# A change to a kernel

A Trainium2 kernel in raw Bass. Each change is traced through the code before it is run; then its result is given, and at the end why.

## The inputs

From the reference program:

~~~python
D_MODEL = 1024
BATCH = 1
SEQ = 128
DEPTH = 2
DEC_BATCH = 1
DEC_SEQ = 128
PAST_LEN = 128
GRID_W = 64
ROPE_THETA = 10000.0
BLOCK_Q = 128
WINDOW = 128
HD = 64
H_A = 8
NOPE_A = 64
ROPE_A = 32
V_A = 64
Q_LORA = 256
KV_LORA = 128
H_B = 8
KVH_B = 2
H_C = 16
KVH_C = 4
AB_IN = Q_LORA + KV_LORA + ROPE_A + H_B * HD + 2 * KVH_B * HD
AB_OUT = H_A * V_A + H_B * HD
C_IN = H_C * HD + 2 * KVH_C * HD
C_OUT = H_C * HD
N_EXPERTS = 16
N_GROUPS = 4
EXPERTS_PER_GROUP = N_EXPERTS // N_GROUPS
TOP_K = 2
D_EXPERT = 512
ALPHA = (2 * DEPTH) ** 0.25
BETA = (8 * DEPTH) ** -0.25
N_EVEN = (DEPTH + 1) // 2
N_ODD = DEPTH // 2
NEG_INF = -1e30
EPS = 1e-6
kernel_name = "hybrid_mla_swa_gqa_moe_diffusion_step"
~~~

The reference program's inputs, by name, type and shape:

~~~text
x_prompt: float32 [1, 128, 1024]
x_sample: float32 [1, 128, 1024]
c: float32 [1, 1024]
cache_mla_ckv: float32 [1, 1, 128, 128]
cache_mla_kpe: float32 [1, 1, 128, 32]
cache_swa_k: float32 [1, 1, 128, 2, 64]
cache_swa_v: float32 [1, 1, 128, 2, 64]
cache_gqa_k: float32 [1, 1, 128, 4, 64]
cache_gqa_v: float32 [1, 1, 128, 4, 64]
c_ctx: float32 [1024]
w_mod: float32 [2, 1024, 6144]
b_mod: float32 [2, 6144]
ln_g: float32 [2, 2, 1024]
ln_b: float32 [2, 2, 1024]
w_in_ab: float32 [1, 1024, 1184]
mla_q_norm: float32 [1, 256]
mla_w_uq: float32 [1, 256, 768]
mla_kv_norm: float32 [1, 128]
mla_w_ukv: float32 [1, 128, 1024]
swa_sink: float32 [1, 8]
w_out_ab: float32 [1, 1024, 1024]
w_in_c: float32 [1, 1024, 1536]
gqa_q_norm: float32 [1, 64]
gqa_k_norm: float32 [1, 64]
w_out_c: float32 [1, 1024, 1024]
router_w: float32 [1024, 16]
router_bias: float32 [16]
exp_w_gate: float32 [2, 16, 1024, 512]
exp_w_up: float32 [2, 16, 1024, 512]
exp_w_down: float32 [2, 16, 512, 1024]
~~~

## The kernel

This version passes the check below. Parts that the changes do not touch are left out, as marked.

~~~python
from contextlib import ExitStack
import numpy as np
import concourse.bass as bass
from concourse import mybir
F32 = mybir.dt.float32
I32 = mybir.dt.int32
ALU = mybir.AluOpType
ACT = mybir.ActivationFunctionType
AX = mybir.AxisListType
P = 128
G = 2
D = 1024
KD = D // P
# ... lines 14 to 32 left out
N_EXP, N_GRP, PER_GRP, F_EXP = 16, 4, 4, 512
# ... lines 34 to 37 left out
HALF = 512
BLK = 4096
RING = 10
C_ID, C_TRI, C_ONE, C_SEL, C_BIAS, C_IOTA, C_PRIO, C_LOW, C_COSA, C_SINA, C_COSB, C_SINB = (
# ... lines 42 to 45 left out
N_MOD = 6 * D // HALF
# ... lines 47 to 76 left out
def plan_blocks():
    order = [("mod", 0, c) for c in MOD_PIECES[0]] + [("win", 0, b) for b in range(3)]
    order += [("mod", 0, c) for c in MOD_PIECES[1]] + [("wout", 0, 1), ("lora", 0, 0)]
    order += [("mod", 0, c) for c in MOD_PIECES[2]] + [("wout", 0, 0)] + [("mod", 1, c) for c in MOD_PIECES[0]]
    order += expert_blocks(0)
    order += [("win", 1, b) for b in range(len(WIN[1]))] + [("mod", 1, c) for p in (1, 2) for c in MOD_PIECES[p]]
# ... lines 83 to 85 left out
def plan_slots(order):
    held = [("wout", 0, 1), ("lora", 0, 0), ("wout", 0, 0)]
    last_mod = order.index(("mod", 1, 3))
    freed = [b for b in order[:last_mod + 1] if b not in held] + held + order[last_mod + 1:]
    slot_of, slot, uses, total, earlier, landed = {}, [], [0] * RING, [0] * RING, [], []
# ... lines 91 to 100 left out
def attention_units(layer):
# ... lines 102 to 105 left out
    for g in range(G):
        for kv in range(KVH_B if layer == 0 else KVH_C):
            add("gqa", g, kv)
    if layer == 0:
        for g in range(G):
            for quad in range(2):
                add("mla", g, quad)
    return units
def attention_steps(layer):
    make = {0: [("qa", 0), ("kn", 0, 0)], 1: [("va", 0), ("qaT", 0)], 2: [("qa", 1), ("kn", 1, 0)],
# ... lines 116 to 122 stand in the diff
    n = len(attention_units(layer))
    steps = [("S", 0), ("S", 1)]
    steps.append(("mc" if layer else "me", 0))
    for u in range(n):
        steps.append(("T", u))
        steps += between[layer].get(u, [])
        if u > 0:
            steps.append(("Y", u - 1))
        steps.append(("V", u))
# ... lines 132 to 138 stand in the diff
    return [base + 2 * kv + heads[i] // 2 for i in range(0, len(heads), 2)]
class Turns:
    def __init__(self):
        self.count = [0] * 8
        self.at = {}
    def use(self, key, bank, n=1):
        assert key not in self.at
        self.at[key] = (bank, self.count[bank])
        self.count[bank] += n
def plan_turns():
    t = Turns()
    t.use(("mod", 0, 0), 7)
    t.use(("lnT",), 5)
    t.use(("modT", 0, 0), 6)
    for l in range(DEPTH):
        for s in range(2):
            for g in range(G):
                for q in range(2):
                    t.use(("hT", l, s, g, q), 2 * g + q)
            if s == 0:
                if l == 0:
                    for b in range(len(WIN[l])):
                        for g in range(G):
                            t.use(("z", l, b, g), (2 * b + g) % 4)
                    t.use(("mod", l, 1), 3)
                else:
                    for g in range(G):
                        for b in range(len(WIN[l])):
                            t.use(("z", l, b, g), b)
                if l == 0:
                    for g in range(G):
                        t.use(("qT", 0, g, 0), 4 + g)
                    t.use(("kT", 0, 0), 6)
                    t.use(("qlatT",), 7)
                    t.use(("ckvT",), 4)
                    t.use(("krT",), 5)
                else:
                    for g in range(G):
                        for j in range(2):
                            t.use(("qT", 1, g, j), (4 if g == 0 else 2) + j)
                        t.use(("kT", 1, g), 6 if g == 0 else 2)
                for g in range(G):
                    for hf in range(2):
                        t.use(("y", l, 0, g, hf), 2 * g + hf)
                for step in attention_steps(l):
                    name, u = step[:2]
                    if name == "S":
                        t.use(("S", l, u), 4 + u % 2)
                    elif name == "T":
                        t.use(("T", l, u), 6)
                    elif name == "V":
                        t.use(("O", l, u), 7)
                    elif name == "kn":
                        t.use(step, 6 if step[1:] == (2, 1) else 7)
                    elif name in ("qa", "qaT"):
                        t.use(step, 6 if name == "qa" else 7)
                    elif name == "va":
                        t.use(step, 6)
# ... lines 197 to 203 stand in the diff
                t.use(("logits", l), 0)
                for g in range(G):
                    for q in range(2):
                        t.use(("hr", l, g, q), (1, 2, 3, 1)[2 * g + q])
                t.use(("pos", l), 7)
                t.use(("all", l), 7)
                if l == 0:
                    t.use(("modT", 1, 0), 6)
                for a in range(2):
                    t.use(("gu", l, a), 4 + a, N_PAIR)
                    t.use(("xe", l, a), a, N_PAIR)
                    t.use(("ye", l, a), 7 - 5 * a, N_PAIR - a)
# ... lines 216 to 222 stand in the diff
                for i, (g, hf) in enumerate(((0, 0), (0, 1), (1, 0), (1, 1))):
                    t.use(("y", l, 1, g, hf), (3, 0, 1, 2)[i])
            for i, key in enumerate([(0, 0), (1, 0), (0, 1), (1, 1)]):
                t.use(("ln", l, s) + key, (7, 4, 6, 5)[i])
    return t.at
# ... lines 228 to 236 left out
def hybrid_backbone(nc, i_, o_):
# ... lines 238 to 242 left out
    slot, earlier, landed = plan_slots(order)
    lora_n = index[("lora", 0, 0)]
    expert_rows = [nc.dram_tensor(f"expert_rows{l}", (2 * N_AWAY * SLOTS, D), F32, kind="Internal").ap()
                   for l in range(DEPTH)]
    row_pairs = [r.rearrange("(q p) c -> q p c", p=P) for r in expert_rows]
    with ExitStack() as ctx:
        def sb(name, cols, dt=F32):
            return ctx.enter_context(nc.sbuf_tensor(name, [P, cols], dt))
# ... lines 251 to 253 left out
        x = sb("x", G * D)[:].rearrange("p (g d) -> p g d", g=G)
        rows = sb("rows", HALF)
        mods = [sb(f"mod{l}", HALF) for l in range(DEPTH)]
# ... lines 257 to 271 left out
        bnmv = sb("bnmv", G * 2)[:].rearrange("p (g s) -> p g s", g=G)
# ... lines 273 to 290 left out
        cmax = sb("cmax", 1)
# ... lines 292 to 300 left out
        bank = [ctx.enter_context(nc.psum_tensor(f"bank{b}", [P, HALF], F32)) for b in range(8)]
# ... lines 302 to 328 left out
        s_xn = sem("normalised_x_ready")
        s_ab = sem("modulation_columns_ready")
# ... lines 331 to 347 left out
        ident = cst(C_ID, P)
        tri = cst(C_TRI, P)
        ones = cst(C_ONE, P)
        def ar(off, n):
            return arena[:, off:off + n]
        hT = ar(0, G * D).rearrange("p (g k t) -> p g k t", g=G, k=KD)
        xn = ar(2048, G * D).rearrange("p (g d) -> p g d", g=G)
        hr = ar(2048, G * D).rearrange("p (g d) -> p g d", g=G)
        xn_odd = ar(4096, G * D).rearrange("p (g d) -> p g d", g=G)
        gcopy = ar(0, G * D).rearrange("p (g d) -> p g d", g=G)
        z = {0: ar(4096, G * AB_IN).rearrange("p (g c) -> p g c", g=G),
             1: ar(4096, G * C_IN).rearrange("p (g c) -> p g c", g=G)}
        rope_cos, rope_sin = ar(1024, 1280), ar(2304, 1280)
        qTc = ar(0, 2048).rearrange("p (g j t) -> p g j t", g=G, j=8)
# ... lines 362 to 367 stand in the diff
        kbT = ar(o0 + 2304, 384)
        cache_vb, cache_kb, cache_c = ar(o0 + 2688, 128), ar(o0 + 2816, 128), ar(o0 + 2944, 160)
        qa = ar(o0 + 2816, 384).rearrange("p (h c) -> p h c", h=4)
        qa_cos, qa_sin = z[0][:, 0, 0:128], z[0][:, 0, 128:256]
        o1 = 4096 + G * C_IN
        kcT = ar(o1, 768).rearrange("p (j t) -> p j t", j=2)
        cache_kc, cache_vc = ar(o1 + 768, 256), ar(o1 + 1024, 256)
        oT_odd = [ar(o1 + 1280 + 256 * b, 256) for b in range(2)]
        sq = ar(2048, 1280).rearrange("p (h c) -> p h c", c=HD)
        odd_cos, odd_sin = ar(4096, HALF), ar(4608, HALF)
        rk_gt, rk_eq = ar(9216, 128), ar(9344, 128)
        sp_in, sp_at, sp_eq = (ar(9472 + 32 * i, 32).rearrange("p (g e) -> p g e", g=G)[:, :, 0:2 * N_AWAY]
                               for i in range(3))
        ov_w = [ar(5504 + 1024 * b, 1024) for b in range(2)]
        oh = [ar(HALF * b, HALF).rearrange("p (g c) -> p g c", g=G) for b in range(3)]
        xeT = [ar(4096 + D * b, D) for b in range(3)]
        ye_sb = ar(7168, D)
        e_sb, hid, t_sb = (ar(8192 + 256 * i, 256) for i in range(3))
        hp = ar(8960, 768)
        oh_ov = xeT[1][:, 0:384].rearrange("p (g c) -> p g c", g=G)
        ye_ov = ye_sb[:, HALF:D]
        ye_end = xeT[2]
        ohT = ar(4096, HALF)
# ... lines 391 to 401 left out
        def full(key, e=None):
            b, t = turn[key]
            return filled[b], (t + 1 if e is None else e + (t + 1))
        def saved(key, e=None):
            b, t = turn[key]
            return drained[b], (t + 1 if e is None else e + (t + 1))
        def room(eng, key, e=None):
            b, t = turn[key]
            if e is not None:
                eng.wait_ge(drained[b], e + t)
            elif t > 0:
                eng.wait_ge(drained[b], t)
        def root(key):
            return ROOTS.index(key) + 1
        def fill(key):
            return filled[turn[key][0]], 1
        def drain(key):
# ... lines 419 to 424 stand in the diff
        w_in = {0: i_["w_in_ab"][0].rearrange("(k p) c -> p k c", p=P),
                1: i_["w_in_c"][0].rearrange("(k p) c -> p k c", p=P)}
        w_out = {0: i_["w_out_ab"][0].rearrange("(k p) c -> p k c", p=P),
                 1: i_["w_out_c"][0].rearrange("(k p) c -> p k c", p=P)}
# ... lines 429 to 436 left out
        def kTa(group, b):
            return ar(HALF * b, HALF) if group % 2 == 0 else z[0][:, b, Z_QB:Z_KB]
        qTa = [v.rearrange("p (h t) -> p h t", h=4) for v in (ar(1024, HALF), block_ap(lora_n)[:, 2560:3072])]
        va = [ar(1536, HALF), block_ap(lora_n)[:, 3072:3584]]
# ... lines 441 to 448 left out
        def _(sp):
            def load_block(n):
# ... lines 451 to 454 left out
                if kind == "mod":
# ... lines 456 to 486 left out
            def overflow(l):
# ... lines 488 to 490 left out
                with sp.If(most > SLOTS):
                    with sp.Fori(0, N_EXP) as e:
                        with sp.Fori(0, N_CHUNKS - 1) as c:
                            q = (e * (N_CHUNKS - 1) + c) * 12
                            for p in range(12):
# ... lines 496 to 498 left out
                                else:
                                    a = w_down_k[e + l * N_EXP, p - 8, :, 0:HALF]
                                    b = w_down_k[e + l * N_EXP, p - 8, :, HALF:D]
                                sp.dma_start(ov_w[p % 2][:, 0:HALF], a).then_inc(o[f"piece{p % 2}"], 16)
                                sp.dma_start(ov_w[p % 2][:, HALF:D], b).then_inc(o[f"piece{p % 2}"], 16)
# ... lines 504 to 533 left out
            for g, name in enumerate(("y_prompt", "y_sample")):
                for hf in range(2):
# ... lines 536 to 539 left out
                    cols = slice(hf * HALF, (hf + 1) * HALF)
                    sp.dma_start(o_[name][0][:, cols], x[:, g, cols]).then_inc(s_out, 16)
            sp.wait_ge(s_out, 16 * 10)
        @block.tensor
        def _(pe):
            def bcast(key, lhs_col, rhs):
                room(pe, key)
                nc.tensor.matmul(pb(key)[:], lhs_col.to_broadcast([P, P]), rhs,
                                 start=True, stop=True).then_inc(*fill(key))
            def mod_row(key, l, part, g, hf):
                bcast(key, cst(C_SEL + 2 * (2 * part + hf) + g, 1), mods[l][:])
            def ln_row(key, l, s, which, hf):
                bcast(key, cst(C_ID + LN_ROW + 8 * which + 2 * (2 * l + s) + hf, 1), rows[:])
            def modulation(l, piece, used=()):
                key = ("mod", l, piece)
                room(pe, key)
                chunks = MOD_PIECES[piece]
                out = pb(key)
                for c in chunks:
                    n = index[("mod", l, c)]
# ... lines 560 to 573 left out
            def turn_rows(key, src, c0, n):
                room(pe, key)
                for q in range(4):
                    mm = nc.tensor.matmul(pb(key)[:, q * n:(q + 1) * n], src[:, q * P:(q + 1) * P], cst(c0, n),
                                          start=True, stop=True)
                mm.then_inc(*fill(key))
            def mod_columns(l, s):
                turn_rows(("modT", l, s), mods[l], C_SEL + 12 * s, 8)
            def keep_busy(key, n):
                room(pe, key)
# ... lines 584 to 604 stand in the diff
            def turn_back(l):
                for g in range(G):
                    for q in range(2):
                        key = ("hr", l, g, q)
                        room(pe, key)
                        pe.wait_ge(*saved(("hT", l, 1, g, q)))
                        for k in range(4):
                            mm = nc.tensor.transpose(pb(key)[:, k * P:(k + 1) * P], hT[:, g, 4 * q + k, :], ident)
                        mm.then_inc(*fill(key))
            def project(l):
                for b, (c0, c1) in enumerate(WIN[l]):
# ... lines 616 to 618 left out
                    for g in range(G):
                        key = ("z", l, b, g)
                        room(pe, key)
                        if b == 0:
                            pe.wait_ge(*saved(("hT", l, 0, g, 1)))
                            pe.wait_ge(*saved(("hT", l, 0, g, 0)))
                        for k in range(KD):
                            mm = nc.tensor.matmul(pb(key)[:, 0:c1 - c0], hT[:, g, k, :], w[:, k, :],
# ... lines 627 to 630 left out
            def project_odd():
                for g in range(G):
                    for b, (c0, c1) in enumerate(WIN[1]):
                        if (g, b) == (1, 3):
                            odd_heads(0)
# ... lines 636 to 638 left out
                        room(pe, key)
                        if b == 0:
                            pe.wait_ge(*saved(("hT", 1, 0, g, 1)))
                            pe.wait_ge(*saved(("hT", 1, 0, g, 0)))
                        for k in range(KD):
                            mm = nc.tensor.matmul(pb(key)[:, 0:c1 - c0], hT[:, g, k, :], w[:, k, :],
# ... lines 645 to 648 left out
            def odd_heads(g):
                pe.wait_ge(s_zfin, 3 + g)
                for a in range(2):
                    transposes(("qT", 1, g, a), [z[1][:, g, (4 * a + j) * P:(4 * a + j + 1) * P] for j in range(4)])
                keys = []
                for a in range(2):
                    keys.append(z[1][:, g, Z_KC + a * P:Z_KC + (a + 1) * P])
                    if g == 1:
                        keys.append(cache_kc[:, a * P:(a + 1) * P])
                if g == 1:
                    pe.wait_ge(s_cache, 96)
                transposes(("kT", 1, g), keys)
            def mod_pair(key):
                l, first = EVEN_PAIRS[key[1]] if key[0] == "me" else (1, ODD_PAIRS[key[1]])
                room(pe, key)
                out = pb(key)
                for c in (first, first + 1):
                    n = index[("mod", l, c)]
# ... lines 667 to 673 left out
                    mm.then_inc(*release(n))
                if (l, first) == (1, 0):
                    nc.tensor.matmul(out[0:32, :], cst(C_BIAS + 32, 32, DEPTH * N_MOD), rows[0:DEPTH * N_MOD, :],
                                     start=False, stop=True, skip_group_check=True).then_inc(*fill(key))
                else:
# ... lines 679 to 687 stand in the diff
                mod_columns(l, 1)
            def transposes(key, ins, width=P):
                room(pe, key)
                for j, a in enumerate(ins):
                    mm = nc.tensor.transpose(pb(key)[0:width, j * P:(j + 1) * P], a, ident)
                mm.then_inc(*fill(key))
            def scores(l, unit):
                u, kind, g, kv, heads = unit
                key = ("S", l, u)
                room(pe, key)
# ... lines 698 to 725 left out
            def turn_probs(l, unit):
                u = unit[0]
                key = ("T", l, u)
                room(pe, key)
                pe.wait_ge(s_p, u + 1 + 12 * l)
                for j in range(4):
                    mm = nc.tensor.transpose(pb(key)[:, j * P:(j + 1) * P], prob[u % 2][:, j * P:(j + 1) * P], ident)
                mm.then_inc(*fill(key))
            def values(l, unit):
                u, kind, g, kv, heads = unit
                key = ("O", l, u)
                room(pe, key)
# ... lines 738 to 757 left out
            def out_project(l, unit):
                u, _, g, _, _ = unit
                pe.wait_ge(*saved(("O", l, u)))
                for ci, c in enumerate(unit_chunks(l, unit)):
# ... lines 762 to 766 left out
                    for hf in range(2):
                        key = ("y", l, 0, g, hf)
                        if first:
                            room(pe, key)
                        mm = nc.tensor.matmul(pb(key)[:], out_T(l, u)[:, ci * P:(ci + 1) * P],
                                              w[:, (c % 4) * D + hf * HALF:(c % 4) * D + (hf + 1) * HALF],
# ... lines 773 to 777 left out
            def mla_keys(key):
# ... lines 779 to 782 left out
                room(pe, key)
# ... lines 784 to 789 left out
            def mla_queries(key):
                g, quad = key[1] // 2, key[1] % 2
                room(pe, key)
# ... lines 793 to 797 left out
            def mla_values(key):
                g, quad = key[1] // 2, key[1] % 2
                room(pe, key)
# ... lines 801 to 810 left out
            def attention(l):
# ... lines 812 to 824 left out
                                          cache_c[:, KV_LORA - NOPE_A:KV_LORA + ROPE_A]], width=QK_A)
                    pe.wait_ge(*saved(("qT", 0, 0, 0)))
                    pe.wait_ge(*saved(("qT", 0, 1, 0)))
                    pe.wait_ge(*saved(("kT", 0, 0)))
                units = attention_units(l)
# ... lines 830 to 848 stand in the diff
                if (l, s) == (0, 0):
                    first = pb(("ln", l, s, 0, 0))
                    room(pe, ("ln", l, s, 0, 0))
                    for n in (lora_n, index[("wout", 0, 0)]):
                        nc.tensor.matmul(first[:, 0:2], ident, const[:, 0:2], start=True, stop=True,
# ... lines 854 to 858 left out
            def logits(l, g):
                key = ("logits", l)
                if g == 0:
                    room(pe, key)
                pe.wait_ge(*saved(("hT", l, 1, g, 0)))
                pe.wait_ge(*saved(("hT", l, 1, g, 1)))
                for k in range(KD):
                    mm = nc.tensor.matmul(pb(key)[:, g * N_EXP:(g + 1) * N_EXP], hT[:, g, k, :], rw[:, k, :],
                                          start=(g == 0 and k == 0), stop=(k == KD - 1), skip_group_check=True)
# ... lines 868 to 875 stand in the diff
                pe.wait_ge(s_ch, l + 1)
                out = pb(key)
# ... lines 878 to 884 stand in the diff
                                 skip_group_check=True).then_inc(*fill(("all", l)))
                keep_busy(("xe", l, 0), 1)
            def gather(out, onehot, chunks, width):
                for i, k in enumerate(chunks):
                    for g in range(G):
# ... lines 890 to 893 left out
            def turn_hidden(out):
                for c in range(2):
                    mm = nc.tensor.transpose(out[:, c * P:(c + 1) * P], hid[:, c * P:(c + 1) * P], ident)
                    yield mm
            def turn_onehots(l):
                room(pe, ("ohT", l))
                for i, gated in enumerate((oh[0], oh[1])):
                    for g in range(G):
                        c = i * 256 + g * P
                        mm = nc.tensor.transpose(pb(("ohT", l))[:, c:c + P], gated[:, g, P:2 * P], ident)
                mm.then_inc(*fill(("ohT", l)))
            def gate_up(l, a, n, i, p, b, used):
                key = ("gu", l, a)
                room(pe, key, p)
# ... lines 908 to 921 left out
            def hidden_turned(l, a, p, used=None):
                room(pe, ("tp", l), p * 2 + a)
# ... lines 924 to 928 left out
            def down(l, p, n, i, second):
# ... lines 930 to 932 left out
                for h in range(2):
                    pe.wait_ge(*got(n + h, i))
                    w = block_ap(n + h).rearrange("p (a k c) -> p a k c", a=2, k=2)
                    for hf in range(2):
                        key, e = out[hf]
                        if h == 0:
                            room(pe, key, e)
# ... lines 940 to 949 left out
            def pair(l, j, i=None):
# ... lines 951 to 960 left out
                room(pe, ("xe", l, 0), p + 1)
                gather(pb(("xe", l, 0)), ahead, range(0, 4), P).then_inc(*fill(("xe", l, 0)))
                room(pe, ("xe", l, 1), p + 1)
                gather(pb(("xe", l, 1)), ahead, range(4, 6), P)
                room(pe, ("tp", l), p * 2 + 1)
# ... lines 966 to 971 left out
            def spread(l, hf, pair_rows, which, done):
                for g in range(G):
                    key = ("y", l, 1, g, hf)
                    if which == 0:
                        room(pe, key)
# ... lines 977 to 1001 left out
            def experts(l):
# ... lines 1003 to 1006 left out
                for h in range(2):
                    room(pe, ("xe", l, h), 0)
                    gather(pb(("xe", l, h)), oh[0], range(4 * h, 4 * h + 4), P).then_inc(*fill(("xe", l, h)))
                if l == 0:
                    pe.wait_ge(*saved(("me", 3)))
# ... lines 1012 to 1016 left out
            def overflow(l):
# ... lines 1018 to 1020 left out
                with pe.If(most > SLOTS):
                    for g in range(G):
                        for hf in range(2):
                            pe.wait_ge(*saved(("gate", l, 1, g, hf)))
                            pe.wait_ge(*full(("y", l, 1, g, hf)))
                    pe.sem_inc(o["used"], 2)
                    with pe.Fori(0, N_EXP) as e:
                        with pe.Fori(0, N_CHUNKS - 1) as c:
# ... lines 1029 to 1032 left out
                            for p in range(12):
                                if p == 8:
# ... lines 1035 to 1037 left out
                                    for g in range(G):
                                        mm = nc.tensor.transpose(bank[6][:, 256 + g * P:256 + (g + 1) * P],
                                                                 oh_ov[:, g, SLOTS:3 * SLOTS], ident)
# ... lines 1041 to 1068 left out
            for l in range(DEPTH):
                if l == 0:
# ... lines 1071 to 1075 left out
                    pe.wait_ge(*saved(("mod", 0, 0)))
                    mod_columns(0, 0)
                modulated(l, 0)
                if l == 0:
                    project(0)
                    modulation(0, 1, (index[("win", 0, len(WIN[0]) - 1)],))
                else:
# ... lines 1083 to 1091 stand in the diff
                ln_rows(l, 1)
        @block.vector
        def _(dve):
            ch = Chain(dve, s_dve)
            V = nc.vector
            def mod_ab(l, s):
# ... lines 1098 to 1102 left out
                if t == 0:
                    V.tensor_scalar(a_, scale, 1.0, None, ALU.add)
                    V.tensor_copy(b_, shift).then_inc(*drain(key))
                    dve.wait_ge(*saved(key))
                else:
# ... lines 1108 to 1113 left out
                    V.tensor_tensor(b_, b_, shift, ALU.add).then_inc(*drain(key))
                    dve.wait_ge(*saved(key))
                dve.sem_inc(s_ab, 1)
            def modulated_columns(l, s):
                t = 2 * l + s
                key = ("hT", l, s, 1, 1)
                dve.wait_ge(*full(key))
                for k in range(4, 8):
                    ins = V.tensor_scalar(hT[:, 1, k, :], pb(key)[:, (k - 4) * P:(k - 3) * P], ab[:, t % 2, 0, 1, k:k + 1],
                                          ab[:, t % 2, 1, 1, k:k + 1], ALU.mult, ALU.add)
                ins.then_inc(*drain(key))
            def add_modulation(l, piece):
                key = ("mod", l, piece)
                dve.wait_ge(*full(key))
                V.tensor_tensor(mods[l][:], mods[l][:], pb(key)[:], ALU.add).then_inc(*drain(key))
# ... lines 1129 to 1141 left out
            def normalise_even():
# ... lines 1143 to 1148 left out
                for g in range(G):
                    for i, (c0, c1) in enumerate(((0, Z_CKV), (Z_CKV, Z_KPE))):
                        ch.then(V.tensor_tensor_reduce(ar(0, c1 - c0), zz[:, g, c0:c1], zz[:, g, c0:c1], 1.0, 0.0,
# ... lines 1152 to 1168 left out
                for key, dst in ((("kT", 0, 0), kbT), (("qlatT",), qlatT.rearrange("p g c t -> p (g c t)")),
                                 (("ckvT",), ckvT)):
                    dve.wait_ge(*full(key))
                    V.tensor_copy(dst, pb(key)[:, 0:dst.shape[1]]).then_inc(*drain(key))
            def odd_stats(g):
# ... lines 1174 to 1176 left out
                ch.then(V.tensor_reduce(part, sq, AX.X, ALU.add))
# ... lines 1178 to 1199 left out
            def odd_keys(g):
                key = ("kT", 1, g)
                dve.wait_ge(*full(key))
                if g == 0:
                    V.tensor_copy(kcT[:, :, 0:P], pb(key)[:, 0:2 * P].rearrange("p (j t) -> p j t", j=2)
                                  ).then_inc(*drain(key))
                else:
                    V.tensor_copy(kcT[:, :, P:3 * P], pb(key)[:].rearrange("p (j t) -> p j t", j=2)
                                  ).then_inc(*drain(key))
# ... lines 1209 to 1213 left out
            def unit_max(l, unit):
# ... lines 1215 to 1218 left out
                ch.then(V.tensor_reduce(mx[b][:, 0:nh], pb(("S", l, u))[:].rearrange("p (h k) -> p h k", h=nh),
                                        AX.X, ALU.max))
# ... lines 1221 to 1238 left out
            def attention(l):
                units = attention_units(l)
                for step in attention_steps(l):
                    name, u = step[:2]
# ... lines 1243 to 1246 left out
                    elif name == "T":
                        dve.wait_ge(*full(("T", l, u)))
                        V.tensor_copy(probT[u % 2], pb(("T", l, u))[:]).then_inc(*drain(("T", l, u)))
                        if u + 1 < len(units):
                            unit_normalise(l, units[u + 1])
                    elif name == "qa":
                        dve.wait_ge(*full(step))
                        V.tensor_copy(qa.rearrange("p h c -> p (h c)"), pb(step)[:, 0:4 * QK_A]).then_inc(*drain(step))
                        if u >= 2:
                            dve.wait_ge(*saved(step))
                            v = qa[:, :, NOPE_A:QK_A].rearrange("p h (a c) -> p h a c", a=2)
                            rotate(v, cst(C_COSA, 16), cst(C_SINA, 16), qa_cos, qa_sin).then_inc(s_qa, 1)
                    elif name == "va":
                        n = 256 * (1 + u // 2)
                        dve.wait_ge(*full(step))
                        V.tensor_copy(va[u % 2][:, 0:n], pb(step)[:, 0:n]).then_inc(*drain(step))
                    elif name == "me" and u == 2:
                        dve.wait_ge(*full(step))
                        V.tensor_copy(mods[1][:], pb(step)[:]).then_inc(*drain(step))
                    elif name == "me":
                        dve.wait_ge(*full(step))
                        dve.wait_ge(*saved(("mod", 0, 1) if u == 0 else ("me", u - 1)))
                        m = mods[EVEN_PAIRS[u][0]]
                        V.tensor_tensor(m[:], m[:], pb(step)[:], ALU.add).then_inc(*drain(step))
                    elif name == "mc":
                        dve.wait_ge(*full(step))
                        dve.wait_ge(*saved(("mc", u - 1) if u else ("me", 3)))
                        V.tensor_tensor(mods[1][:], mods[1][:], pb(step)[:], ALU.add).then_inc(*drain(step))
                    elif name == "n1":
                        (odd_rotated() if u else odd_scaled(1))
                    elif name == "g1":
                        odd_keys(1)
# ... lines 1279 to 1290 stand in the diff
                dve.wait_ge(*saved(key))
                ch.then(V.scalar_tensor_tensor(out=x[:, g, cols], in0=x[:, g, cols],
                                               scalar=ALPHA if s == 0 else 1.0, in1=upd,
                                               op0=ALU.mult, op1=ALU.add))
                last = V.bn_stats(bnst[:, g, hf, :], x[:, g, cols])
                if hf == 1:
                    ch.then(last)
                    ch.then(V.bn_aggr(bnmv[:, g, :], bnst[:, g].rearrange("p h s -> p (h s)")))
# ... lines 1299 to 1314 stand in the diff
                    normal(l, s, 1)
                    modulated_columns(*((l, 1) if s == 0 else (1, 0)))
                if (l, s) == (1, 1):
                    for g in range(G):
                        for hf in range(2):
# ... lines 1320 to 1329 left out
            def affine(l, s, g, hf):
                cols = slice(hf * HALF, (hf + 1) * HALF)
                kw, kb = ("ln", l, s, 0, hf), ("ln", l, s, 1, hf)
                dve.wait_ge(*full(kw))
                ins = V.scalar_tensor_tensor(out=x[:, g, cols], in0=x[:, g, cols], scalar=bnmv[:, g, 0:1],
# ... lines 1335 to 1337 left out
                else:
                    ins.then_inc(*drain(kw))
# ... lines 1340 to 1342 left out
                ins = V.scalar_tensor_tensor(out=x[:, g, cols], in0=x[:, g, cols], scalar=rstd[:, g:g + 1],
# ... lines 1344 to 1346 left out
                else:
                    ins.then_inc(*drain(kb))
# ... lines 1349 to 1351 left out
            def route(l):
                dve.wait_ge(*saved(("logits", l)))
# ... lines 1354 to 1360 left out
                ch.then(V.tensor_reduce(gsc[:], p6, AX.X, ALU.max))
                g4 = gsc[:].rearrange("p (g q) -> p g q", g=G)
                ch.then(V.tensor_reduce(gmx[:], g4, AX.X, ALU.max))
# ... lines 1364 to 1369 left out
                ch.then(V.tensor_reduce(gmx[:], gp, AX.X, ALU.max))
# ... lines 1371 to 1373 left out
                gt = rk_gt.rearrange("p (q i j) -> p q i j", q=8, i=PER_GRP)
                eq = rk_eq.rearrange("p (q i j) -> p q i j", q=8, i=PER_GRP)
                V.tensor_tensor(gt, sj, si, ALU.is_gt)
# ... lines 1377 to 1381 left out
                ch.then(V.tensor_reduce(chosen[:], rk_gt.rearrange("p (n j) -> p n j", j=PER_GRP), AX.X, ALU.add))
# ... lines 1383 to 1390 left out
                V.tensor_tensor(pg[:, 0:2, :], w2, out[:, 0:32].rearrange("p (g e) -> p g e", g=G),
                                ALU.add).then_inc(*drain(("pos", l)))
# ... lines 1393 to 1397 left out
                last.then_inc(s_oh, 1)
                ch.then(V.tensor_tensor(wsel[:], aff[:], chosen[:], ALU.mult))
                ch.then(V.tensor_reduce(wden[:], w2, AX.X, ALU.add))
                ch.then(V.reciprocal(wden[:], wden[:]))
                V.tensor_tensor(pg[:, 2:4, :], w2, wden[:].unsqueeze(2).to_broadcast([P, G, N_EXP]),
                                ALU.mult).then_inc(s_wt, 1)
                dve.wait_ge(s_wt, l + 1)
                dve.wait_ge(*full(("all", l)))
                V.tensor_reduce(cmax[:], out[:, 64:80], AX.X, ALU.max).then_inc(*drain(("all", l)))
                dve.wait_ge(*saved(("all", l)))
                V.tensor_copy(over[:], cmax[:]).then_inc(s_over, 1)
            def row_numbers(l):
                n = 2 * N_AWAY
                first = cst(C_FIRST, n).unsqueeze(1).to_broadcast([P, G, n])
                at, w = pg[:, 0:2, 0:n], pg[:, 2:4, 0:n]
                k2 = spot[:].rearrange("p (g r) -> p g r", g=G)
# ... lines 1414 to 1418 left out
                V.tensor_reduce(k2[:, :, 0], sp_at, AX.X, ALU.max)
                ch.then(V.tensor_reduce(k2[:, :, 1], sp_at, AX.X, ALU.add))
                ch.then(V.tensor_tensor(k2[:, :, 1], k2[:, :, 1], k2[:, :, 0], ALU.subtract))
                for r in range(2):
# ... lines 1423 to 1425 left out
                    ch.then(V.tensor_reduce(w2[:, :, r], sp_eq, AX.X, ALU.add))
                ch.then(V.tensor_scalar(spot[:], spot[:], -1.0, 0.0, ALU.add, ALU.max))
                V.tensor_copy(spot_i[:], spot[:]).then_inc(s_spot, 1)
            def rows_taken(l):
# ... lines 1430 to 1435 left out
                for g in range(G):
                    r0 = back[l][:, g, 0]
                    for hf in range(2):
                        dve.wait_ge(*saved(("gate", l, 1, g, hf)))
                    ch.then(V.tensor_tensor(r0, r0, gcopy[:, g], ALU.mult))
# ... lines 1441 to 1449 left out
            def both_hidden(l, p, halves=(0, 1)):
                for a in halves:
                    dve.wait_ge(s_ge, p * 2 + (N_EXP * l + a + 1))
                    hidden(pb(("gu", l, a)), s_dve_e, p * 2 + (N_EXP * l + a), drain(("gu", l, a)),
                           full(("tp", l), p * 2) if a else None)
            def first_half_out(l, p):
                dve.wait_ge(*full(("ye", l, 0), p))
                V.tensor_copy(ye_sb[:, 0:HALF], pb(("ye", l, 0))[:]).then_inc(*drain(("ye", l, 0)))
# ... lines 1458 to 1508 left out
        def _(act):
            A = nc.scalar
            def copy_out(key, dst, src=None):
                act.wait_ge(*full(key))
                A.activation(dst, pb(key)[:] if src is None else src, ACT.Copy).then_inc(*drain(key))
# ... lines 1514 to 1520 stand in the diff
                t, key = 2 * l + s, ("hT", l, s, g, q)
                act.wait_ge(*full(key))
                for k in range(4 * q, 4 * q + 4):
                    ins = A.activation(hT[:, g, k, :], pb(key)[:, (k - 4 * q) * P:(k - 4 * q + 1) * P],
                                       ACT.Identity, bias=ab[:, t % 2, 1, g, k:k + 1],
                                       scale=ab[:, t % 2, 0, g, k:k + 1])
                ins.then_inc(*drain(key))
            def projected(l, b, g):
                c0, c1 = WIN[l][b]
                key = ("z", l, b, g)
                dst, src = z[l][:, g, c0:c1], pb(key)[:, 0:c1 - c0]
                if (l, b) in ((0, 1), (1, 0), (1, 1)):
                    dst = dst.rearrange("p (j v c) -> p j v c", j=4, v=2)
                    src = src.rearrange("p (v j c) -> p j v c", j=4, v=2)
                copy_out(key, dst, src)
            def odd_queries(g):
                for a in range(2):
                    copy_out(("qT", 1, g, a), qTc[:, g, 4 * a:4 * a + 4].rearrange("p j t -> p (j t)"))
            def unit_exp(l, unit):
# ... lines 1540 to 1551 left out
                ins.then_inc(*drain(("S", l, u)))
            def attention(l):
                units = attention_units(l)
                for step in attention_steps(l):
                    name, u = step[:2]
                    if step == ("Y", len(units) - 1):
# ... lines 1558 to 1560 left out
                    elif name == "V":
                        n = P * len(unit_chunks(l, units[u]))
                        copy_out(("O", l, u), out_T(l, u)[:, 0:n], pb(("O", l, u))[:, 0:n])
                    elif name == "kn":
                        copy_out(step, kTa(u, step[2])[0:NOPE_A, :], pb(step)[0:NOPE_A, :])
                    elif name == "qaT":
                        copy_out(step, qTa[u % 2][0:QK_A].rearrange("p h t -> p (h t)"), pb(step)[0:QK_A, :])
# ... lines 1568 to 1579 stand in the diff
                key = ("logits", l)
                act.wait_ge(*full(key))
                A.activation(aff[:], pb(key)[:, 0:32], ACT.Sigmoid).then_inc(*drain(key))
                for g in range(G):
                    rows_ = hr[:, g, :].rearrange("p (k m) -> p m k", k=KD)
                    for q in range(2):
                        copy_out(("hr", l, g, q), rows_[:, 64 * q:64 * q + 64, :],
# ... lines 1587 to 1592 left out
            def hidden_out(l, a, p):
                act.wait_ge(*full(("tp", l), p * 2 + a))
                A.activation(hp[:, 256 * a:256 * a + 256], pb(("tp", l))[:, 0:256], ACT.Copy).then_inc(*drain(("tp", l)))
            def gathered(l, h, p, b):
                act.wait_ge(*full(("xe", l, h), p))
                A.activation(xeT[b][:, h * HALF:(h + 1) * HALF], pb(("xe", l, h))[:], ACT.Copy).then_inc(*drain(("xe", l, h)))
            def half_out(key, p, dst):
                act.wait_ge(*full(key, p))
                A.activation(dst, pb(key)[:], ACT.Copy).then_inc(*drain(key))
            def pair(l, j, i=None):
# ... lines 1603 to 1615 left out
                half_out(("ye", l, 1), p, ye_sb[:, HALF:D])
            def last_pair(l):
                p = N_PAIR - 1
                copy_out(("ohT", l), ohT)
# ... lines 1620 to 1625 left out
                half_out(("ye_end", l), None, ye_end[:, HALF:D])
# ... lines 1627 to 1648 left out
            for l in range(DEPTH):
                if l == 0:
                    key = ("lnT",)
                    act.wait_ge(*full(key))
                    A.activation(lnT_flat, pb(key)[:, 0:64], ACT.Copy).then_inc(*drain(key))
                    act.wait_ge(*saved(key))
                    act.sem_inc(s_lnT, 1)
                    copy_out(("mod", 0, 0), mods[0][:])
                if l == 0:
                    modulated(0, 0)
                if l == 0:
# ... lines 1660 to 1669 left out
                    for g in range(G):
                        copy_out(("qT", 0, g, 0), qbT[:, g].rearrange("p j t -> p (j t)"))
# ... lines 1672 to 1674 left out
                    copy_out(("krT",), krT[NOPE_A:QK_A, :], pb(("krT",))[NOPE_A:QK_A, 0:384])
# ... lines 1676 to 1703 left out
                modulated(l, 1)
# ... lines 1705 to 1707 left out
                if l == 0:
                    modulated(1, 0)
        @block.gpsimd
        def _(pool):
# ... lines 1712 to 1726 left out
            def onehots(dst, a, copies, step):
                iota = cst(C_IOTA, SLOTS)
                c0 = SLOTS * a
                for g in range(G):
                    last = Q.tensor_scalar(dst[:, g, c0:c0 + SLOTS], iota, cur[:, g, a:a + 1], None, ALU.is_equal)
                    for d in range(copies):
                        c = c0 + step + SLOTS * d
# ... lines 1734 to 1800 left out
_OUTS = [("y_prompt", (1, P, D)), ("y_sample", (1, P, D)), ("new_mla_ckv", (1, 1, P, KV_LORA)),
# ... lines 1802 to 1819 left out
~~~

## The check

Each version is built for the chip and then run in the instruction-level simulator with its race detector on. The run must end, and the outputs must be finite and agree with the reference within bounds. A version can fail by a data race, a semaphore race, a deadlock, NaN or inf, wrong values, a read of memory that it has not written, or a refusal by the build. The simulator fills memory that was never written with NaN and refuses most reads of bytes that still belong to an earlier tile.

## Change 1, to the kernel above

~~~diff
--- before.py
+++ after.py
@@ -116,7 +116,7 @@
             3: [("va", 1), ("qaT", 1)], 4: [("qa", 2), ("kn", 2, 0)], 5: [("kn", 2, 1), ("qaT", 2)],
             6: [("va", 2), ("kn", 3, 0)], 7: [("qa", 3), ("kn", 3, 1)], 8: [("va", 3)]}
     between = {0: {1: [("me", 1)], 3: [("me", 2)], 5: [("me", 3)], 8: [("qaT", 3)],
-                   11: [("mt", 0)]},
+                   9: [("gt", 0), ("mt", 0)], 10: [("gt", 1), ("au", 0)], 11: [("au", 1), ("nm", 0)]},
                1: {0: [("n1", 0)], 1: [("mc", 1), ("n1", 1)], 2: [("mc", 2), ("g1", 0)], 3: [("gt", 0)],
                    4: [("gt", 1)], 5: [("mc", 3), ("au", 0)], 6: [("au", 1)], 7: [("mt", 1), ("nm", 0)]}}
     behind = {8: [("ht", 0)], 9: [("ht", 1)], 11: [("lg", 0)]}
@@ -132,7 +132,7 @@
         if u + 2 < n:
             steps.append(("S", u + 2))
         steps += (make if layer == 0 else behind).get(u, [])
-    return steps + [("Y", n - 1)]
+    return steps + [("Y", n - 1)] + ([("ht", 0), ("ht", 1)] if layer == 0 else [])
 def unit_chunks(layer, unit):
     _, kind, g, kv, heads = unit
     base = (4 if layer == 0 else 0) if kind == "gqa" else 0
@@ -197,7 +197,7 @@
                     elif name in ("me", "mc"):
                         t.use(step, 7)
                     elif name == "gt":
-                        t.use(("gate", 1, 0, 0, u), 7)
+                        t.use(("gate", l, 0, 0, u), 7)
                     elif name == "mt":
                         t.use(("modT", l, 1), 1 if l else 5)
             else:
@@ -216,7 +216,7 @@
                 t.use(("ye_end", l), 4)
                 t.use(("tp", l), 6, N_EXP)
                 t.use(("ohT", l), 3)
-            for g in range(1 if (l, s) == (1, 0) else 0, G):
+            for g in range(1 - s, G):
                 for hf in range(2):
                     t.use(("gate", l, s, g, hf), (4, 6)[hf] if s == 0 else hf)
             if s == 1:
@@ -362,6 +362,7 @@
         prob = [ar(2048 + HALF * b, HALF) for b in range(2)]
         probT = [ar(3072 + HALF * b, HALF) for b in range(2)]
         o0 = 4096 + G * AB_IN
+        xn_early = ar(o0 + 1280, D)
         ckvT, krT = ar(o0, 384), ar(o0 + 384, 384)
         qlatT = ar(o0 + 768, 512).rearrange("p (g c t) -> p g c t", g=G, c=2)
         qbT = ar(o0 + 1280, 1024).rearrange("p (g j t) -> p g j t", g=G, j=4)
@@ -419,6 +420,8 @@
             return drained[turn[key][0]], 1
         def pb(key):
             return bank[turn[key][0]]
+        def norm_rows(l, s, g):
+            return xn_early if (l, s, g) == (0, 0, 0) else (xn_odd if (l, s) == (1, 0) else xn)[:, g]
         def out_T(l, u):
             return (oT_even if l == 0 else oT_odd)[u % 2]
         w_mod = i_["w_mod"].rearrange("l (p k) c -> l p k c", k=KD)
@@ -584,21 +587,21 @@
                 for _ in range(n):
                     nc.tensor.matmul(pb(key)[:], ident, const[:, 0:HALF], start=True, stop=True, skip_group_check=True)
             def modulated(l, s):
-                for g in range(1 if (l, s) == (1, 1) else 0, G):
+                for g in range(s, G):
                     if (l, s) == (0, 0):
                         pe.wait_ge(s_x, 32)
                     else:
-                        keep_busy(("hT", l, s, g, 0), 3 if (l, s) == (1, 1) else 3 - g)
+                        keep_busy(("hT", l, s, g, 0), 3 if s == 1 else 3 - g)
                         pe.wait_ge(s_xn, G * (2 * l + s - 1) + g + 1)
                     for q in range(2):
                         rows_turned(l, s, g, q)
             def rows_turned(l, s, g, q):
-                src = x if (l, s) == (0, 0) else xn_odd if (l, s) == (1, 1) else xn
+                src = x[:, g] if (l, s) == (0, 0) else norm_rows(l, 0, g) if s == 1 else norm_rows(l - 1, 1, g)
                 key = ("hT", l, s, g, q)
                 room(pe, key)
                 for k in range(4):
                     mm = nc.tensor.transpose(pb(key)[:, k * P:(k + 1) * P],
-                                             src[:, g, (4 * q + k) * P:(4 * q + k + 1) * P], ident)
+                                             src[:, (4 * q + k) * P:(4 * q + k + 1) * P], ident)
                     if (l, s, g, q, k) == (1, 1, 1, 0, 0):
                         mm.then_inc(*release(index[("wout", 1, 1)]))
                 mm.then_inc(*fill(key))
@@ -679,9 +682,9 @@
                     nothing = tri[0:DEPTH * N_MOD, 0:1].to_broadcast([DEPTH * N_MOD, 32])
                     nc.tensor.matmul(out[0:32, 0:2], nothing, rows[0:DEPTH * N_MOD, 0:2],
                                      start=False, stop=True, skip_group_check=True).then_inc(*fill(key))
-            def odd_gate(hf):
-                pe.wait_ge(*saved(("mc", 0)))
-                mod_row(("gate", 1, 0, 0, hf), 1, 2, 0, hf)
+            def early_gate(l, hf):
+                pe.wait_ge(*saved(("mc", 0) if l else ("mod", 0, 1)))
+                mod_row(("gate", l, 0, 0, hf), l, 2, 0, hf)
             def late_columns(l):
                 for key in ((("mc", 1), ("mc", 2)) if l else (("me", 0), ("me", 1))):
                     pe.wait_ge(*saved(key))
@@ -830,19 +833,19 @@
                 do = {"S": lambda k: scores(l, units[k[1]]), "T": lambda k: turn_probs(l, units[k[1]]),
                       "V": lambda k: values(l, units[k[1]]), "Y": lambda k: out_project(l, units[k[1]]),
                       "kn": mla_keys, "qa": mla_queries, "va": mla_values, "qaT": mla_turn_queries,
-                      "me": mod_pair, "mc": mod_pair, "g1": lambda k: odd_heads(1), "gt": lambda k: odd_gate(k[1]),
+                      "me": mod_pair, "mc": mod_pair, "g1": lambda k: odd_heads(1), "gt": lambda k: early_gate(l, k[1]),
                       "mt": lambda k: late_columns(k[1]), "lg": lambda k: logits(1, 0)}
                 for step in attention_steps(l):
                     if step == ("Y", len(units) - 1):
                         gates(l, 0)
                     if step[0] == "ht":
-                        pe.wait_ge(s_xn, G * 2 + 1)
-                        rows_turned(1, 1, 0, step[1])
+                        pe.wait_ge(s_xn, 2 * G * l + 1)
+                        rows_turned(l, 1, 0, step[1])
                     elif step[0] in do:
                         do[step[0]](step)
             def gates(l, s):
                 pe.wait_ge(*saved(("mc", 3 * s) if l else ("me", 1)))
-                for g in range(1 if (l, s) == (1, 0) else 0, G):
+                for g in range(1 - s, G):
                     for hf in range(2):
                         mod_row(("gate", l, s, g, hf), l, 3 * s + 2, g, hf)
             def ln_rows(l, s):
@@ -868,8 +871,7 @@
                 if g == 1:
                     mm.then_inc(*fill(key))
             def route(l):
-                for g in range(l, G):
-                    logits(l, g)
+                logits(l, 1)
                 turn_back(l)
                 key = ("pos", l)
                 keep_busy(key, 3)
@@ -878,7 +880,6 @@
                 nc.tensor.matmul(out[:, 0:32], tri, chosen[:], start=True, stop=False, skip_group_check=True)
                 nc.tensor.matmul(out[:, 16:32], ones, chosen[:, 0:16], start=False, stop=True,
                                  skip_group_check=True).then_inc(*fill(key))
-                room(pe, ("all", l))
                 everyone = pb(("all", l))[:, 64:80]
                 nc.tensor.matmul(everyone, ones, chosen[:, 0:16], start=True, stop=False, skip_group_check=True)
                 nc.tensor.matmul(everyone, ones, chosen[:, 16:32], start=False, stop=True,
@@ -1083,9 +1084,10 @@
                     project_odd()
                 attention(l)
                 ln_rows(l, 0)
-                modulated(l, 1)
                 if l == 0:
                     pe.wait_ge(s_load, SMALL_LOADS)
+                    logits(0, 0)
+                modulated(l, 1)
                 route(l)
                 experts(l)
                 overflow(l)
@@ -1279,12 +1281,12 @@
                     elif name == "mt":
                         mod_ab(u, 1)
                     elif name == "au":
-                        add_up(1, 0, 0, u)
+                        add_up(l, 0, 0, u)
                     elif name == "nm":
-                        normal(1, 0, 0)
+                        normal(l, 0, 0)
             def add_up(l, s, g, hf):
                 cols = slice(hf * HALF, (hf + 1) * HALF)
-                key, upd = ("y", l, s, g, hf), (xn_odd if (l, s) == (1, 0) else xn)[:, g, cols]
+                key, upd = ("y", l, s, g, hf), norm_rows(l, s, g)[:, cols]
                 dve.wait_ge(*full(key))
                 dve.wait_ge(*saved(("gate", l, s, g, hf)))
                 V.tensor_tensor(upd, pb(key)[:], gcopy[:, g, cols], ALU.mult).then_inc(*drain(key))
@@ -1299,16 +1301,16 @@
                     V.tensor_scalar(ss[:, g:g + 1], bnmv[:, g, 1:2], EPS, None, ALU.add).then_inc(s_stat, 1)
             def normal(l, s, g):
                 dve.wait_ge(s_rstd, root(("ln", l, s, g)))
-                V.tensor_scalar((xn_odd if (l, s) == (1, 0) else xn)[:, g, :], x[:, g, :], bnmv[:, g, 0:1],
+                V.tensor_scalar(norm_rows(l, s, g), x[:, g, :], bnmv[:, g, 0:1],
                                 rstd[:, g:g + 1], ALU.subtract, ALU.mult).then_inc(s_xn, 1)
             def layer_norm(l, s):
                 if (l, s) == (1, 0):
                     dve.wait_ge(s_out, 96)
-                else:
+                if s == 1:
                     add_up(l, s, 0, 0)
                     add_up(l, s, 0, 1)
                 add_up(l, s, 1, 0)
-                if l == 0:
+                if (l, s) == (0, 1):
                     normal(l, s, 0)
                 add_up(l, s, 1, 1)
                 if (l, s) != (1, 1):
@@ -1514,7 +1516,7 @@
             def modulated(l, s):
                 t = 2 * l + s
                 act.wait_ge(s_ab, t + 1)
-                for g in range(1 if (l, s) == (1, 1) else 0, G):
+                for g in range(s, G):
                     for q in range(2 - g):
                         columns_out(l, s, g, q)
             def columns_out(l, s, g, q):
@@ -1568,12 +1570,12 @@
                     elif name == "g1":
                         odd_queries(1)
                     elif name == "gt":
-                        copy_out(("gate", 1, 0, 0, u), gcopy[:, 0, u * HALF:(u + 1) * HALF])
+                        copy_out(("gate", l, 0, 0, u), gcopy[:, 0, u * HALF:(u + 1) * HALF])
                     elif name == "ht":
-                        act.wait_ge(s_ab, 4)
-                        columns_out(1, 1, 0, u)
+                        act.wait_ge(s_ab, 2 * l + 2)
+                        columns_out(l, 1, 0, u)
             def gates(l, s):
-                for g in range(1 if (l, s) == (1, 0) else 0, G):
+                for g in range(1 - s, G):
                     for hf in range(2):
                         copy_out(("gate", l, s, g, hf), gcopy[:, g, hf * HALF:(hf + 1) * HALF])
             def route(l):
~~~

### Trace

1. Hunks in order.
 - `between[0]`: `("mt", 0)` moves from u=11 to u=9; `gt`, `au` and `nm` are new at 9 to 11 in layer 0.
 - `attention_steps`: layer 0 gains `("ht", 0), ("ht", 1)` after the last Y.
 - `plan_turns`: the key is `("gate", l, 0, 0, u)` on bank 7; late gates cover `range(1 - s, G)`.
 - Arena: `xn_early = ar(o0 + 1280, D)`.
 - `norm_rows` selects the normalised rows per (l, s, g).
 - PE `modulated`, `rows_turned`: `range(s, G)` and a source per g.
 - PE `early_gate`: waits `("mod", 0, 1)` in layer 0.
 - PE `attention`, `gates`: the `ht` threshold becomes `2 * G * l + 1`; g starts at `1 - s`.
 - PE `route`: only `logits(l, 1)`; `room(pe, ("all", l))` is removed.
 - PE main loop: `logits(0, 0)` goes ahead of `modulated(0, 1)`.
 - DVE: `au`, `nm`, `add_up`, `normal` and `layer_norm` follow the same split.
 - ACT: `modulated`, `gt`, `ht` and `gates` likewise.

2. Is y of group 0 finished before `au`? The step `12 * l` in the s_p wait gives 12 units in layer 0. Group 1 has twice the units of group 0: gqa g0 is 0–1, gqa g1 is 2–5, mla g0 is 6–7, mla g1 is 8–11. Y7 is issued in iteration 8, and `au` 0 comes in iteration 10. The line that raises fill for y is left out, so its flag is not guessed at; `dve.wait_ge(*full(key))` guards the read.

3. Does `xn_early` land on live data? o0 = 4096 + 2·1184 = 6464, so it covers 7744..8768, exactly qbT (o0+1280, 1024 columns); kbT starts at o0+2304 = 8768. qbT feeds the gqa scores 0–5, and S5 is issued in iteration 3. The first write, `au` 0 in iteration 10, follows a wait on `saved` of gate 0, whose matmul PE issued in iteration 9, after S5. The Trainium skill's tensor-engine page states that MATMULs start and complete in program order, so the reads are over.

4. Does gcopy[:, 0], ar(0..1024), overwrite mla keys? `kTa` for even groups is ar(512·b, 512). Group 2 serves units 8 and 9, and S9 is issued in iteration 7. ACT writes the first half only after `full` of the gate matmul of iteration 9, and group 3 keeps its keys in z. qTa[0] and va[0] start at 1024 and 1536. This closes.

5. Is mods[0] settled when `early_gate(0, hf)` reads it? It waits only on `("mod", 0, 1)`, while DVE adds `me` 0 and `me` 1 afterwards. `me` sits on bank 7, and the gate's own `room` on bank 7 waits for every earlier drain of that bank, including the drain on the `me` 1 add of iteration 1. Those drains close the question, not the named wait.

6. Does `mt` on bank 5 in iteration 9 stall? Neighbours on bank 5 are S9 (iteration 7) and S11 (end of iteration 9), and the plan walks the same list. T9 on PE already waits for s_p of unit 9, so S9 has been exponentiated. DVE reaches `mod_ab` right after its T9 work and drains modT; S11 then has room. No cycle.

7. Bank 7 in iterations 9 to 11: O8, gate 0, O9, gate 1, O10, O11. ACT meets `gt` before `V` in the same order. `nm` in iteration 11 waits s_rstd after the DVE copy of T11, so DVE owes PE nothing further for V11 or Y11. The code of the rstd producer is left out; its order of requests, (0,0,0) before (0,0,1), has not changed.

8. `ht` in layer 0: PE waits s_xn ≥ 1, met by `normal(0, 0, 0)`. `rows_turned(0, 1, 0, q)` takes `norm_rows(0, 0, 0)`, which is xn_early. `room` on banks 0 and 1 waits for the drains of y(0,0,0,·) by `au`. ACT waits s_ab ≥ 2, set by `mod_ab(0, 1)`. hT[:, 0] lands on gcopy[:, 0], already read by `au`. `modulated(0, 1)` then waits 0+1+1 = 2; layer 1 waits 3 and 4, then 5 at `ht`. The counts agree.

9. Other rows sources: (1,0) reads `norm_rows(0, 1, g)` = xn, as `normal(0, 1, g)` wrote it; (1,1) reads xn_odd. `logits(0, 0)` takes bank 0 after hT(0,1,0,0), waits on both saved halves, and follows the s_load wait for rw. It holds.

10. What did the removed `room(pe, ("all", l))` order? The plan has `t.use(("pos", l), 7)` and then `t.use(("all", l), 7)`: the same bank, consecutive turns. The removed line made PE wait until `pos` was drained. Now PE issues the `pos` matmuls, with `.then_inc(*fill(key))`, and at once `nc.tensor.matmul(everyone, ones, ...)` into columns 64:80 of bank 7, all 128 partitions.

11. What does DVE do meanwhile? It reads `out[:, 0:32].rearrange(...)` from the same bank and raises `drain(("pos", l))` on that instruction. The data it needs is signalled by the fill of `pos`, raised just before the `everyone` matmuls. Could another PE wait separate them? `s_ch` ≥ l + 1 precedes the `pos` matmuls, and there is none between the `pos` fill and `everyone`. The next PE wait on bank 7 comes after them.

12. Do disjoint columns excuse it? The Trainium skill's PSUM page says that a TensorE write and a VectorE read on one bank and quadrant at once collide even at disjoint columns, and that guarding is by bank × quadrant. Both accesses span all four quadrants of bank 7. Nothing orders the DVE read against the `everyone` write, in either layer.

13. Weighing. Rows, thresholds and turn order of the early group-0 path close on their own waits. The one open place is bank 7 in `route`: a PE write and a DVE read with no semaphore between them, since the only guard was deleted. Neither deadlock nor wrong counts are expected before it. The forecast is a data race of the PSUM bank kind, met first in layer 0's `route`. The remaining doubt is whether the detector judges by bank or by bytes, as the columns differ.

Verdict before the run: it fails with a data race (chance of passing: 27 in 100).

### Result

The version failed with a data race.

~~~text
PsumBankConflict: PSUM bank conflict (core 0): DVE READ(bank7) and the earlier PE WRITE(bank7) both use PSUM bank 7, partitions 0-31, and nothing orders them: the earlier instruction is PE instruction #505 and engine DVE is only synchronized with PE instructions through #503.
Prior Instruction I-1474 :  PE Matmult out=[dt.float32@bank7_set+64:[[512, 128], [1, 16]]] in=[dt.float32@chosen_set+16:[[32, 128], [1, 16]], dt.float32@const_set+256:[[676, 128], [1, 128]]] start_tensor_calc=False stop_tensor_calc=True tile_size=(128, 128) tile_position=(0, 0)  update:S[filled7]++1
Current Instruction I-4206 : DVE TensorTensor wait:S[filled7]>=31 out=[dt.float32@pg_set:[[64, 128], [1, 32]]] in=[dt.float32@wsel_set:[[32, 128], [1, 32]], dt.float32@bank7_set:[[512, 128], [1, 32]]] op=AluOpType.add  update:S[drained7]++1
~~~

## Trying a fix

Steps 10 to 12 found this. PE #505 is the second `everyone` matmul, at `bank7_set+64`; DVE's `filled7>=31` read is synchronised only through PE #503. Deleting `room(pe, ("all", l))` exposed bank 7. Restoring it makes PE await `drain(("pos", l))` in both layers.

~~~diff
--- before.py
+++ after.py
@@ -881,4 +881,5 @@
                 nc.tensor.matmul(out[:, 16:32], ones, chosen[:, 0:16], start=False, stop=True,
                                  skip_group_check=True).then_inc(*fill(key))
+                room(pe, ("all", l))
                 everyone = pb(("all", l))[:, 64:80]
                 nc.tensor.matmul(everyone, ones, chosen[:, 0:16], start=True, stop=False, skip_group_check=True)
~~~

The restored wait holds both `everyone` matmuls until the DVE read of `pos` has drained bank 7. That read needs only the `pos` fill, already issued, so no cycle arises, and the turn plan already counts both keys. The remaining risk is a fault hidden behind the first one, chiefly in layer 1 or where `xn_early` meets later arena users in left-out lines. The printed waits and turn counts otherwise agree, so a pass is likely. Chance of passing: 90 in 100.

The patched version passed the check.

The pass confirms that the restored wait removes the reported conflict and brings no deadlock; the patched version was not run on a chip. The patch is a cure: it restores the one deleted line and keeps the early group-0 path. It gives up the overlap that the deletion opened, the `everyone` matmuls beside the DVE read of `pos`. Both layers are mended, since `route` serves both. Another place to mend would be separate banks for `pos` and `all`, with a wait for the earlier turns of the new bank.

## Why change 1 failed

The deciding rule, in the message and the Trainium skill's PSUM page alike, goes by bank and quadrant, not by columns. Before the change `room(pe, ("all", l))` kept PE from the next turn on bank 7 until DVE had drained `pos`. By that page a chip is harmed whenever the two accesses overlap: `PSUM_COLLISION`, status 1004 and mostly wrong data in the read. Not run on a chip.

The trace in hindsight. Steps 10 to 12 decided it, and the pair they named is the pair in the message.

Step 7 is false in one item: "Bank 7 in iterations 9 to 11: O8, gate 0". `V` 8 belongs to iteration 8, so the list starts at gate 0; its conclusion is unaffected.

The result settles the doubt left in step 13: the detector judges by bank and partitions. The other counts hold when recomputed (o0 = 6464, 7744..8768, thresholds 2, 3, 4, 5).

Step 2's split into units and fill of y, and step 7's rstd producer, rest on left-out lines. The patched version passed, so no second fault showed.

To carry over. When a change deletes a wait between two PSUM turns on one bank, check whether another engine can still read or write the first turn while TensorE writes the second; by the PSUM page, different columns of the bank do not excuse it, while different 32-partition quadrants do.
